# A change to a kernel

A Trainium2 kernel in raw Bass. Each change is traced through the code before it is run; then its result is given, and at the end why.

## The inputs

From the reference program:

~~~python
D_MODEL = 1024
BATCH = 1
SEQ = 1024
DEPTH = 1
HEAD_DIM = 64
RET_HEADS = 8
NSA_Q_HEADS = 8
NSA_KV_HEADS = 2
NSA_GROUP = NSA_Q_HEADS // NSA_KV_HEADS
RET_WIDTH = RET_HEADS * HEAD_DIM
NSA_WIDTH = NSA_Q_HEADS * HEAD_DIM
MIX_WIDTH = RET_WIDTH + NSA_WIDTH
KV_WIDTH = NSA_KV_HEADS * HEAD_DIM
RET_CHUNK = 128
RET_THETA = 10000.0
ROPE_THETA = 500000.0
ROPE_DIM = HEAD_DIM // 4
CMP_BLOCK = 32
CMP_STRIDE = 16
CMP_HIDDEN = 256
SEL_BLOCK = 64
SEL_TOPK = 16
WINDOW = 512
NSA_QBLOCK = 64
N_BRANCH = 3
D_FF = 2816
CONV_WIDTH = 3
PLE_DIM = 256
EPS = 1e-6
IN_SIZES = [RET_WIDTH, RET_WIDTH, RET_WIDTH, RET_WIDTH,
            NSA_WIDTH,
            KV_WIDTH, KV_WIDTH, KV_WIDTH, KV_WIDTH, KV_WIDTH, KV_WIDTH,
            NSA_Q_HEADS * N_BRANCH]
IN_WIDTH = int(sum(IN_SIZES))
IN_SPLITS = [int(v) for v in np.cumsum(IN_SIZES)[:-1]]
kernel_name = 'hymba_retnet_nsa_convffn_ple'
_drawn_inputs = setup_inputs
def setup_inputs(seed: int = 0) -> dict:
    key = jax.random.key(seed)
    ks = jax.random.split(key, 24)
    nrm = lambda k, shape, s: jax.random.normal(k, shape, jnp.float32) * s
    L = DEPTH
    inp = {}
    inp['x'] = nrm(ks[0], (BATCH, SEQ, D_MODEL), 1.0)
    inp['p'] = nrm(ks[1], (DEPTH, BATCH, SEQ, PLE_DIM), 1.0)
    offset = jax.random.randint(ks[2], (BATCH, 1), 0, 4096, dtype=jnp.int32)
    inp['positions'] = offset + jnp.arange(SEQ, dtype=jnp.int32)[None, :]
    inp['norm_mix_w'] = 1.0 + nrm(ks[3], (L, D_MODEL), 0.02)
    inp['w_in'] = nrm(ks[4], (L, D_MODEL, IN_WIDTH), D_MODEL ** -0.5)
    inp['ret_gn_w'] = 1.0 + nrm(ks[5], (L, RET_WIDTH), 0.02)
    inp['cmp_pos'] = nrm(ks[6], (L, CMP_BLOCK, HEAD_DIM), 0.02)
    inp['cmp_k_w1'] = nrm(ks[7], (L, CMP_BLOCK * HEAD_DIM, CMP_HIDDEN), (CMP_BLOCK * HEAD_DIM) ** -0.5)
    inp['cmp_k_w2'] = nrm(ks[8], (L, CMP_HIDDEN, HEAD_DIM), CMP_HIDDEN ** -0.5)
    inp['cmp_v_w1'] = nrm(ks[9], (L, CMP_BLOCK * HEAD_DIM, CMP_HIDDEN), (CMP_BLOCK * HEAD_DIM) ** -0.5)
    inp['cmp_v_w2'] = nrm(ks[10], (L, CMP_HIDDEN, HEAD_DIM), CMP_HIDDEN ** -0.5)
    inp['w_out'] = nrm(ks[11], (L, MIX_WIDTH, D_MODEL), MIX_WIDTH ** -0.5)
    inp['norm_ffn_w'] = 1.0 + nrm(ks[12], (L, D_MODEL), 0.02)
    inp['ffn_w_up'] = nrm(ks[13], (L, D_MODEL, 2 * D_FF), D_MODEL ** -0.5)
    inp['ffn_conv_w'] = nrm(ks[14], (L, CONV_WIDTH, D_FF), CONV_WIDTH ** -0.5)
    inp['ffn_conv_b'] = nrm(ks[15], (L, D_FF), 0.01)
    inp['ffn_w_down'] = nrm(ks[16], (L, D_FF, D_MODEL), D_FF ** -0.5)
    inp['ple_w'] = nrm(ks[17], (L, PLE_DIM, D_MODEL), PLE_DIM ** -0.5)
    inp['ple_gate_w'] = nrm(ks[18], (L, D_MODEL, D_MODEL), D_MODEL ** -0.5)
    inp['final_norm_w'] = 1.0 + nrm(ks[19], (D_MODEL,), 0.02)
    return inp
def setup_inputs(seed=0):
    import zlib
    import numpy as np
    out = dict(_drawn_inputs(seed))
    spreads = {}
    factors = {'norm_mix_w': 3.512,
     'ret_gn_w': 6.956,
     'cmp_pos': 57.99,
     'norm_ffn_w': 11.945,
     'ffn_conv_b': 32.301,
     'final_norm_w': 22.845,
     'p': 8.0,
     'ple_w': 8.0,
     'ple_gate_w': 8.0}
    for name, (base, spread) in spreads.items():
        noise = np.random.default_rng([zlib.crc32(name.encode()), seed]).standard_normal(out[name].shape)
        drawn = base * np.exp(spread * noise) if base else spread * noise
        out[name] = __import__('jax').numpy.asarray(drawn.astype(out[name].dtype))
    for name, factor in factors.items():
        out[name] = (out[name] * factor).astype(out[name].dtype)
    return out
~~~

## The kernel

This version passes the check below. Parts that the changes do not touch are left out, as marked.

~~~python
from contextlib import ExitStack
import numpy as np
import concourse.bass as bass
from concourse import mybir
ALU = mybir.AluOpType
ACT = mybir.ActivationFunctionType
AX_X = mybir.AxisListType.X
F32 = mybir.dt.float32
F32R = mybir.dt.float32r
BF16 = mybir.dt.bfloat16
I32 = mybir.dt.int32
P = 128
S = 1024
D = 1024
NT = S // P
# ... lines 16 to 18 left out
QH = 8
G = 2
RG = QH // G
CMP_BLOCK, CMP_STRIDE, CMP_HID = 32, 16, 256
NCMP = (S - CMP_BLOCK) // CMP_STRIDE + 1
CJ = CMP_BLOCK // 2
WIN_T = 4
# ... lines 26 to 30 left out
SCALE = HD ** -0.5
# ... lines 32 to 40 left out
DBG = {}
C_ID = 0
C_DIAG = C_ID + P
C_FAR = C_DIAG + P
C_CMP = C_FAR + P
C_DT = C_CMP + NT * HD
C_KD = C_DT + RH * P
C_QD = C_KD + RH
# ... lines 49 to 55 stand in the diff
    c[:, C_ID:C_ID + P] = p == f
    c[:, C_DIAG:C_DIAG + P] = np.where(f <= p, 0.0, MASKED)
    c[:, C_FAR:C_FAR + P] = np.where(f > p, 0.0, MASKED)
    n = np.arange(NCMP)[None, None, :]
    t = np.arange(NT)[None, :, None] * P + np.arange(P)[:, None, None]
    cm = np.zeros((P, NT, HD))
    cm[:, :, :NCMP] = np.where(n * CMP_STRIDE + CMP_BLOCK - 1 <= t, 0.0, MASKED)
    c[:, C_CMP:C_CMP + NT * HD] = cm.reshape(P, -1)
    log_g = np.log1p(-np.exp2(-5.0 - np.arange(RH)))
    for h in range(RH):
        c[:, C_DT + h * P:C_DT + (h + 1) * P] = np.where(f >= p, np.exp(np.maximum(f - p, 0) * log_g[h]), 0.0)
        c[:, C_KD + h] = np.exp((P - 1.0 - np.arange(P)) * log_g[h])
        c[:, C_QD + h] = np.exp((np.arange(P) + 1.0) * log_g[h])
        c[:, C_CD + h] = np.exp(P * log_g[h])
# ... lines 70 to 76 stand in the diff
    for _ in range(3):
        m = 2.0 ** (np.floor(np.log2(rest)) - 7)
        parts.append(float(np.floor(rest / m) * m))
        rest -= parts[-1]
    return parts + [float(np.float32(rest))]
class Region:
    def __init__(self, nc, at):
        self.nc, self.at = nc, at
# ... lines 85 to 89 left out
def build(nc, xt, x, pt, pos, cst_d, wmix_d, wffn_d, gnw, w_in, cpos, ck_w1, ck_w2, cv_w1, cv_w2,
          w_out, w_up, conv_d, w_down, ple_w, ple_gw, fnw, out):
    proj_d = nc.dram_tensor("proj_d", [S, 6 * CH + 2 * P], F32, **DBG).ap()
    reto_d = nc.dram_tensor("reto_d", [S, RH * HD], F32, **DBG).ap()
    ctx = ExitStack()
    with ctx:
        def sem(name):
            return ctx.enter_context(nc.semaphore(name))
# ... lines 98 to 101 left out
        cst = base.put("cst", [P, C_N], F32)
        ident_r = base.put("ident_r", [P, P], F32R)
        ident_b = base.put("ident_b", [P, P], BF16)
        masks_b = base.put("masks_b", [P, 2 * P + NT * HD], BF16)
        wmix = base.put("wmix", [P, NK], F32)
        gates = base.put("gates", [P, NT, QH, 3], F32)
        ident_f = cst[:, C_ID:C_ID + P]
        diag_b, far_b = masks_b[:, 0:P], masks_b[:, P:2 * P]
        cmp_b = masks_b[:, 2 * P:].rearrange("p (t n) -> p t n", t=NT)
        START = base.at
        r1 = Region(nc, START)
        xth = r1.put("xth", [P, NK, S], F32R)
        xtl = r1.put("xtl", [P, NK, S], F32R)
# ... lines 115 to 154 left out
        xraw = r.put("xraw", [P, XR, S], F32)
        xsq = r.put("xsq", [P, 2, S], F32)
        xacc = r.put("xacc", [P, S], F32)
# ... lines 158 to 167 left out
        nsah = a.put("nsah", [P, 4, S], F32R)
        nsal = a.put("nsal", [P, 4, S], F32R)
        reth = a.put("reth", [P, 4, S], F32R)
        retl = a.put("retl", [P, 4, S], F32R)
        OUT_AT = a.at
        aks = a.put("aks", [P, 2, G, S], F32R)
        akx = a.put("akx", [P, 2, G, S], F32R)
        av2 = a.put("av2", [P, 2, NT, G, 2 * HD], F32R)
        cks = a.put("cks", [P, G * NCMP + 2], F32R)
        ckx = a.put("ckx", [P, G * NCMP + 2], F32R)
        cv2 = a.put("cv2", [NCMP, G, 2 * HD], F32R)
        aro = a.put("aro", [P, 2, RH * HD], F32)
        PROB_AT = a.at
        NPR = S + (WIN_T + 1) * P + HD
        prob = a.put("prob", [P, 2, RG, NPR], F32)
# ... lines 183 to 187 left out
        aqr = a.put("aqr", [P, 2, RG * HD], F32)
        aq2 = a.put("aq2", [P, RG, 2, HD], F32R)
        aqt = a.put("aqt", [P, 2, 512], F32R)
        comb = a.put("comb", [P, 2, 2 * P], F32)
        mx = a.put("mx", [P, 4, 2], F32)
        nb = a.put("nb", [P, 4, 2], F32)
        den = a.put("den", [P, 4, 2], F32)
        rd = a.put("rd", [P, 4, 2], F32)
        rd2 = a.put("rd2", [P, 4, 2], F32)
# ... lines 197 to 201 left out
        kspl = b.put("kspl", [P, 2, NT, G, 2, HD], F32R)
        b = Region(nc, START)
        cw1 = b.put("cw1", [P, 2, CJ, CMP_HID], F32)
        cb = b.put("cb", [P, 2, CJ, G * NCMP], F32)
        chidT = b.put("chidT", [P, 2, 2, G * NCMP], F32)
        cw2 = b.put("cw2", [P, 2, 2, HD], F32)
        cposb = b.put("cposb", [P, CJ], F32)
        c2 = b.put("c2", [G * NCMP, 2 * HD], F32R)
# ... lines 210 to 221 left out
        hth = f.put("hth", [P, NK, S], F32R)
        htl = f.put("htl", [P, NK, S], F32R)
# ... lines 224 to 232 left out
        gate = f.put("gate", [P, S + 2], F32)
        act_ = f.put("act_", [P, S], F32)
        ffa = f.put("ffa", [P, S], F32)
        ffh = f.put("ffh", [P, 2, S], F32R)
        ffl = f.put("ffl", [P, 2, S], F32R)
# ... lines 238 to 246 left out
        sig = g.put("sig", [P, 2, CH], F32)
        pmul = g.put("pmul", [P, 2, CH], F32)
        ost = g.put("ost", [P, 2, D], F32)
        fwb = g.put("fwb", [P, D], F32)
        fst = g.put("fst", [P, 3, NT], F32)
        assert g.at >= f.at
        gwraw = g.put("gwraw", [P, RR, 2, CH], F32)
# ... lines 254 to 260 stand in the diff
        wh_done, wl_done, w_used = sem("wh_done"), sem("wl_done"), sem("w_used")
        pj_done, act_ev, dve_rd, dve_st = sem("pj_done"), sem("act_ev"), sem("dve_rd"), sem("dve_st")
        copy_ev = sem("copy_ev")
        store_s = sems("store", NST)
        dve_chain = sem("dve_chain")
        rin_s = sems("rin", 4)
        q2h_done, q2l_done, k2h_done, k2l_done = sem("q2h_done"), sem("q2l_done"), sem("k2h_done"), sem("k2l_done")
# ... lines 268 to 286 left out
        def slice_at(s, k):
            c, t = divmod(s, NT)
# ... lines 289 to 304 left out
        kt_done, cb_done, hid_done, gelu_done = sem("kt_done"), sem("cb_done"), sem("hid_done"), sem("gelu_done")
        ck_done, ckh_done, ckl_done, ckt_done, cks_done, ckx_done = (
            sem("ck_done"), sem("ckh_done"), sem("ckl_done"), sem("ckt_done"), sem("cks_done"), sem("ckx_done"))
        kh_done, kl_done, kk_done, aks_done, akx_done, akx2_done = (
            sem("kh_done"), sem("kl_done"), sem("kk_done"), sem("aks_done"), sem("akx_done"), sem("akx2_done"))
        aqr_in, aro_in = sems("aqr_in", 2), sems("aro_in", 2)
        aqh_done, aql_done = sem("aqh_done"), sem("aql_done")
# ... lines 312 to 317 stand in the diff
        hsq_done, hms_done, hrs_done, hs_done = sem("hsq_done"), sem("hms_done"), sem("hrs_done"), sem("hs_done")
        ht_full, ht_h, ht_l = sem("ht_full"), sem("ht_h"), sem("ht_l")
        wu_in, wd_in, taps_in = sems("wu_in", 2), sem("wd_in"), sems("taps_in", 2)
        wuh_done, wul_done, wdh_done, wdl_done = sem("wuh_done"), sem("wul_done"), sem("wdh_done"), sem("wdl_done")
        up_g, up_v, gate_ev, tap_done, conv_done, silu_done = (
            sem("up_g"), sem("up_v"), sem("gate_ev"), sem("tap_done"), sem("conv_done"), sem("silu_done"))
        ffa_done, ffh_done, ffl_done, dn_done, dn_add = sem("ffa_done"), sem("ffh_done"), sem("ffl_done"), sem("dn_done"), sem("dn_add")
# ... lines 325 to 330 left out
        NV = NT * G
        def key_tiles(v):
            t = v // G
            w0 = max(0, t - WIN_T)
            return ([(0, j, j * P, P) for j in range(t + 1)]
                    + [(1, j, S + (j - w0) * P, P) for j in range(w0, t + 1)]
                    + [(2, 0, S + (WIN_T + 1) * P, NCMP)])
        def plan_attention():
            per = 2 * RG
            slots = [[] for _ in range(per * (NV + 1) + 3)]
            for v in range(NV):
# ... lines 342 to 346 left out
                for j in range(n + 2):
                    if j < n:
                        tail.append(("turn_p", v, j))
# ... lines 350 to 353 left out
                slots[base + per - 1].append(("sum", v))
                slots[base + per].append(("combine", v))
                if v + 1 < NV:
                    slots[per * v].append(("split_q", v + 1))
                    slots[per * v + RG].append(("turn_q", v + 1))
            return slots
        slots = plan_attention()
# ... lines 361 to 367 stand in the diff
            same = [st for st in plan if st[0] == "turn_p" and whole(st) == kind]
            for n, st in enumerate(same):
                place_of[st] = n % ring
                freed_by[st] = outs_of[same[n - ring][1:]] + 1 if n >= ring else 0
        turn_list = sorted(turns_of, key=turns_of.get)
        NTR = 3
        def skip(st):
# ... lines 375 to 396 left out
        def _(sp):
            sp.dma_start(cst[:], cst_d).then_inc(cst_in, 16)
            sp.dma_start(wmix[:], wmix_d).then_inc(cst_in, 16)
            sp.dma_start(posi[:], pos).then_inc(cst_in, 16)
            def load_slice(j):
                if j >= RR:
                    sp.wait_ge(wl_done, j - RR + 1)
                c, k = divmod(j, NK)
# ... lines 405 to 438 left out
            def load_q(v):
                if v >= 2:
                    sp.wait_ge(aql_done, v - 1)
                t, g_ = divmod(v, G)
                at = 4 * CH + g_ * RG * HD
                sp.dma_start(aqr[:, v % 2], proj_d[t * P:(t + 1) * P, at:at + RG * HD]).then_inc(aqr_in[v % 2], 16)
# ... lines 445 to 448 left out
            for v in range(NV):
# ... lines 450 to 452 left out
            sp.wait_ge(qk_done, 2 * RG * NV)
            sp.dma_start(h[:], x.rearrange("(t p) d -> p t d", p=P)).then_inc(h_in, 16)
            sp.wait_ge(pv_done, len(outs_of))
            for j in range(2 * NK):
                if j >= RR:
                    sp.wait_ge(owl_done, j - RR + 1)
                half, k = divmod(j, NK)
# ... lines 460 to 480 left out
            for m in range(2 * NP_ + NK):
# ... lines 482 to 486 left out
                else:
                    half, k = divmod(2 * (m - 2 * NP_), NK)
# ... lines 489 to 497 left out
        def _(pool):
# ... lines 499 to 504 left out
            nc.gpsimd.tensor_tensor(rstd[:], ms[:], cst[:, C_HALF:C_HALF + NT], ALU.pow).then_inc(rstd_done, 1)
            def store(s):
                c, t = divmod(s, NT)
# ... lines 508 to 529 left out
            def ret_norm(r):
                pool.wait_ge(var_done, r + 1)
                nc.gpsimd.tensor_tensor(gst[:, 3], gst[:, 2], cst[:, C_HALF:C_HALF + RH], ALU.pow).then_inc(orstd_done, 1)
            def ret_store(r):
                pool.wait_ge(oout_done, r + 1)
                pool.dma_start(reto_d[r * P:(r + 1) * P, :], oout[:].rearrange("p a d -> p (a d)")).then_inc(reto_s, 16)
            def ret_load_next(r):
                ret_load(r + 1)
            table = {16: [(ret_load_next, ())], 36: [(ret_gate, ())], 43: [(ret_norm, ())], 48: [(ret_store, ())]}
            for s in range(NS + 1):
                for k in range(NK):
                    if k == 0 and s >= 1:
                        store(s - 1)
# ... lines 543 to 548 stand in the diff
                    .then_inc(hrs_done, 1)
            for t in range(NT):
                pool.wait_ge(fms_done, t + 1)
                nc.gpsimd.tensor_tensor(fst[:, 2, t:t + 1], fst[:, 1, t:t + 1], cst[:, C_HALF:C_HALF + 1], ALU.pow) \
                    .then_inc(frs_done, 1)
        @block.scalar
        def _(act):
            act.wait_ge(cst_in, 48)
            nc.scalar.activation(ident_r[:], ident_f, ACT.Copy).then_inc(cst_r, 1)
# ... lines 558 to 563 left out
            for k in range(NK):
                act.wait_ge(xt_in[k % XR], 16 * (k // XR + 1))
                nc.scalar.activation(xth[:, k], xraw[:, k % XR], ACT.Copy, scale=wmix[:, k:k + 1]).then_inc(xh_done, 1)
# ... lines 567 to 570 left out
            act.wait_ge(red_done, 1)
            nc.scalar.activation(tab[:, 1], red[:], ACT.Sin).then_inc(sin_done, 1)
            act.wait_ge(red_done, 2)
            nc.scalar.activation(tab[:, 0], red2[:], ACT.Sin).then_inc(sin_done, 1)
            def evac(s):
                c, t = divmod(s, NT)
# ... lines 577 to 583 left out
                if c in (4, 5):
                    nc.scalar.activation(dst, src, ACT.Copy, scale=by).then_inc(copy_ev, 1)
                elif c == 2:
                    nc.scalar.activation(dst, src, ACT.Copy, scale=by).then_inc(act_ev, 1)
                elif c == 3:
                    nc.scalar.activation(dst, src, ACT.Silu, scale=by).then_inc(act_ev, 1)
                else:
                    nc.scalar.activation(dst[:, 0:2 * P], src[:, 0:2 * P], ACT.Copy, scale=by)
                    nc.scalar.activation(gates[:, t].rearrange("p a b -> p (a b)"), src[:, 2 * P:2 * P + 3 * QH],
                                         ACT.Sigmoid, scale=by).then_inc(act_ev, 1)
# ... lines 594 to 663 left out
            gd = lambda ap: ap.rearrange("p t (g d) -> p t g d", g=G)
            for i in range(2):
                nc.scalar.activation(kspl[:, i, :, :, 0], gd(kraw[:, :, 1 + i]), ACT.Copy).then_inc(kh_done, 1)
            for e in range(8):
                br, g_, q4 = e // 4, e // 2 % 2, e % 2
                act.wait_ge(kk_done, e + 1)
                nc.scalar.activation(aks[:, br, g_, q4 * 512:(q4 + 1) * 512], ps[:, 4 + e % 2, :], ACT.Copy).then_inc(aks_done, 1)
                act.wait_ge(aks_done, e + 1)
                nc.scalar.activation(akx[HD:P, br, g_, q4 * 512:(q4 + 1) * 512],
                                     aks[0:HD, br, g_, q4 * 512:(q4 + 1) * 512].bitcast(F32), ACT.Copy).then_inc(akx_done, 1)
# ... lines 674 to 676 left out
            for i in range(2):
                act.wait_ge(hid_done, i + 1)
                nc.scalar.activation(chidT[:, i].rearrange("p b n -> p (b n)"), ps[:, 6 + i, 0:2 * G * NCMP], ACT.Gelu_apprx_tanh) \
                    .then_inc(gelu_done, 1)
            act.wait_ge(ck_done, 1)
            nc.scalar.activation(c2[:, 0:HD], ps[0:G * NCMP, 1, 0:HD], ACT.Copy)
            nc.scalar.activation(cv2[:, :, 0:HD], ps[0:NCMP, 1, P:2 * P].rearrange("p (g d) -> p g d", g=G), ACT.Copy) \
# ... lines 684 to 687 left out
            def q_split_high(st):
# ... lines 689 to 692 left out
                nc.scalar.activation(aq2[:, :, 0], aqr[:, v % 2].rearrange("p (r d) -> p r d", r=RG), ACT.Copy).then_inc(aqh_done, 1)
            def q_turned(st):
                v = st[1]
                act.wait_ge(tr_full, turns_of[st] + 1)
                if v >= 2:
                    act.wait_ge(qk_done, 2 * RG * (v - 1))
                nc.scalar.activation(aqt[:, v % 2], ps[:, turn_bank(st), :], ACT.Copy).then_inc(tr_h, 1)
            def exponentials(v, i):
# ... lines 701 to 706 stand in the diff
                m = n % 4
                if br == 0:
                    nc.scalar.activation(pr[:, 0:(t + 1) * P], s_[:, 0:(t + 1) * P], ACT.Exp, bias=nb[:, m, 0:1],
# ... lines 710 to 720 stand in the diff
                act.wait_ge(tr_full, turns_of[st] + 1)
                if freed_by[st]:
                    act.wait_ge(pv_done, freed_by[st])
                to = ptw[0:w, at] if whole(st) else pth[0:w, at]
                nc.scalar.activation(to, ps[0:w, turn_bank(st), :], ACT.Copy).then_inc(tr_h, 1)
            def ret_high(st):
                t = st[1]
                act.wait_ge(tr_full, turns_of[st] + 1)
# ... lines 729 to 739 left out
            def nsa_high(st):
                v = st[1]
                t, g_ = divmod(v, G)
                act.wait_ge(csum_done, v + 1)
                nc.scalar.activation(nsah[:, 2 * g_:2 * g_ + 2, t * P:(t + 1) * P],
# ... lines 745 to 747 left out
            for n, slot in enumerate(slots):
                for st in slot:
                    {"split_q": q_split_high, "turn_q": q_turned, "turn_p": p_high, "turn_ret": ret_high,
                     "sum": swap, "combine": nsa_high}.get(st[0], skip)(st)
                if n < 2 * RG * NV:
                    exponentials(*divmod(n, 2 * RG))
# ... lines 754 to 760 left out
            for n in range(OPS):
# ... lines 762 to 764 left out
                if n >= NT:
                    t = n - NT
                    act.wait_ge(op_add, n + 1)
                    nc.scalar.activation(hs[:, t], h[:, t], ACT.Square, accum_out=hst[:, 0, t:t + 1]).then_inc(hsq_done, 1)
            for e in range(2 * NT):
                t, q = divmod(e, 2)
# ... lines 771 to 784 left out
            def ffn_act(f, u, q, first, last=False):
# ... lines 786 to 790 left out
                nc.scalar.activation(gate[:, 2:S + 2], ps[:, 0:2, :].rearrange("p a n -> p (a n)"), ACT.Copy).then_inc(gate_ev, 1)
# ... lines 792 to 795 left out
                nc.scalar.activation(act_[:], gate[:, 2:S + 2], ACT.Identity, scale=taps[:, u, 2:3],
                                     bias=taps[:, u, 3:4]).then_inc(tap_done, 1)
# ... lines 798 to 820 left out
            def gt_high(e):
                t, q = divmod(e, 2)
# ... lines 823 to 825 left out
            def square_out(t):
# ... lines 827 to 829 left out
                nc.scalar.activation(ost[:, t % 2], h[:, t], ACT.Square, accum_out=fst[:, 0, t:t + 1]).then_inc(fsq_done, 1)
# ... lines 831 to 850 left out
        def _(pe):
# ... lines 852 to 858 left out
            def project(s, k):
                c, t = divmod(s, NT)
# ... lines 861 to 871 left out
                        pe.wait_ge(act_ev, act_steps(u + 1))
                tok = slice(t * P, (t + 1) * P)
                first, last = product(ps[:, s % 2, 0:n], (xth[:, k, tok], xtl[:, k, tok]),
                                      (wh[:, j % RW, 0:n], wl[:, j % RW, 0:n]), k == 0, k == NK - 1)
                if (t == NT - 1 and k > 0) or (t == 0 and k == 0 and s > 0):
                    first.then_inc(w_used, 1)
                if k == NK - 1:
# ... lines 879 to 885 stand in the diff
            def turn_q(r, f):
                n = 2 * r + f
                pe.wait_ge(q2l_done, r + 1)
                if n:
                    pe.wait_ge(qt_done, n)
                for i in range(4):
                    mm = transpose_r(ps[:, 2, i * P:(i + 1) * P], q2[:, 4 * f + i].rearrange("p a d -> p (a d)"))
# ... lines 893 to 917 left out
            def cross(r, f, heads):
# ... lines 919 to 924 left out
                for i in heads:
                    hd = 4 * f + i
                    out = ps[:, 6, hd * HD:(hd + 1) * HD]
                    nc.tensor.matmul(out, qt[:, i], sh[:, hd], start=True, stop=False)
                    mm = nc.tensor.matmul(out, qt[:, i], sl[:, hd], start=False, stop=True)
                if 3 in heads:
                    mm.then_inc(cr_done, 1)
            def state_sum(r, hd):
                if r == NT - 1:
                    return
                if hd == 0:
# ... lines 936 to 939 left out
                _, mm = product(ps[:, 5, hd * HD:(hd + 1) * HD],
                                (kdh[:, hd].rearrange("p a d -> p (a d)"), kdl[:, hd].rearrange("p a d -> p (a d)")),
                                (vh[:, hd], vl[:, hd]), True, True)
                if hd == RH - 1:
                    mm.then_inc(kv_done, 1)
            def intra(r, f, i):
# ... lines 946 to 950 left out
                hd = 4 * f + i
                _, mm = product(ps[:, 7, hd * HD:(hd + 1) * HD], (sth[:, i], stl[:, i]), (vh[:, hd], vl[:, hd]), True, True)
# ... lines 953 to 963 left out
            for hd, at in enumerate((6, 7, 8, 13, 14, 19, 20, 21)):
                table[at].append((state_sum, (hd,)))
            pe.wait_ge(cst_r, 1)
# ... lines 967 to 972 left out
            def transpose_f(out, in_, n=P):
                return nc.tensor.transpose(out, in_, ident_f[0:n, 0:n])
# ... lines 975 to 981 left out
            for e in range(8):
                br, g_, q4 = e // 4, e // 2 % 2, e % 2
                pe.wait_ge(kl_done, 1 + br)
                if e >= 2:
                    pe.wait_ge(aks_done, e - 1)
                for i in range(4):
                    mm = transpose_r(ps[:, 4 + e % 2, i * P:(i + 1) * P],
                                     kspl[:, br, 4 * q4 + i, g_].rearrange("p a d -> p (a d)"))
                mm.then_inc(kk_done, 1)
            for i in range(2):
                pe.wait_ge(comp_in[i], 32)
                pe.wait_ge(cb_done, i + 1)
                for half in range(2):
                    for j in range(CJ):
                        mm = nc.tensor.matmul(ps[:, 6 + i, half * G * NCMP:(half + 1) * G * NCMP],
# ... lines 997 to 1000 left out
            for j in range(2):
                nc.tensor.matmul(ps[0:G * NCMP, 1, 0:HD], chidT[:, 0, j], cw2[:, 0, j], start=(j == 0), stop=(j == 1))
            for g_ in range(G):
                for j in range(2):
                    mm = nc.tensor.matmul(ps[0:NCMP, 1, P + g_ * HD:P + (g_ + 1) * HD],
                                          chidT[:, 1, j, g_ * NCMP:(g_ + 1) * NCMP], cw2[:, 1, j], start=(j == 0), stop=(j == 1))
            mm.then_inc(ck_done, 1)
            pe.wait_ge(ckl_done, 1)
            nc.tensor.transpose(ps[:, 2, 0:G * NCMP].bitcast(F32R), c2[:], ident_r[0:G * NCMP, 0:G * NCMP]).then_inc(ckt_done, 1)
# ... lines 1010 to 1020 left out
            def q_turn(st):
                pe.wait_ge(aql_done, st[1] + 1)
                turn_free(st)
                for i in range(RG):
                    mm = transpose_r(ps[:, turn_bank(st), i * P:(i + 1) * P], aq2[:, i].rearrange("p a d -> p (a d)"))
                mm.then_inc(tr_full, 1)
            def qk(v, i):
                n, (t, g_), (r_, br) = 2 * RG * v + i, divmod(v, G), divmod(i, 2)
                pe.wait_ge(tr_h, turns_of["turn_q", v] + 1)
                if n >= 2:
                    pe.wait_ge(exp_done, n - 1)
                q_ = aqt[:, v % 2, r_ * P:(r_ + 1) * P]
                w0 = 0 if br == 0 else max(0, t - WIN_T)
                width = (t + 1 - w0) * P
                for c in range(0, width, 512):
                    w = min(512, width - c)
                    bank = 2 * br + c // 512
                    at = w0 * P + c
                    nc.tensor.matmul(ps[:, bank, 0:w], q_, aks[:, br, g_, at:at + w], start=True, stop=False)
                    masks = []
                    if br and t >= WIN_T and c == 0:
                        masks.append((0, far_b))
                    if c + w == width:
                        masks.append((w - P, diag_b))
                    mm = nc.tensor.matmul(ps[:, bank, 0:w], q_, akx[:, br, g_, at:at + w], start=False, stop=not masks)
                    for m, (off, mask) in enumerate(masks):
                        mm = nc.tensor.matmul(ps[:, bank, off:off + P], ident_b[:], mask, start=False, stop=(m == len(masks) - 1))
                if br:
                    sc_ = ps[:, 3, P:P + HD]
                    nc.tensor.matmul(sc_, q_, cks[:, g_ * NCMP:g_ * NCMP + HD], start=True, stop=False)
                    nc.tensor.matmul(sc_, q_, ckx[:, g_ * NCMP:g_ * NCMP + HD], start=False, stop=False)
                    mm = nc.tensor.matmul(sc_, ident_b[:], cmp_b[:, t], start=False, stop=True)
                mm.then_inc(qk_done, 1)
            def p_turn(st):
                v, j = st[1:]
                _, _, at, w = key_tiles(v)[j]
                pe.wait_ge(norm_done, 2 * RG * (v + 1))
                turn_free(st)
                for r_ in range(RG):
                    mm = transpose_f(ps[0:w, turn_bank(st), r_ * P:(r_ + 1) * P], prob[:, v % 2, r_, at:at + w])
                mm.then_inc(tr_full, 1)
            def pv(st):
                v, j = st[1:]
                tiles = key_tiles(v)
                br, kt, _, w = tiles[j]
                turn, g_ = ("turn_p", v, j), v % G
# ... lines 1067 to 1073 left out
                vals = cv2[:, g_] if br == 2 else av2[:, br, kt, g_]
# ... lines 1075 to 1091 left out
            for n, slot in enumerate(slots):
                for st in slot:
                    {"turn_q": q_turn, "turn_p": p_turn, "output": pv, "turn_ret": ret_turn}.get(st[0], skip)(st)
                if n + 1 < 2 * RG * NV:
                    qk(*divmod(n + 1, 2 * RG))
            pe.wait_ge(exp_done, 2 * RG * NV)
            pe.wait_ge(tr_l, low_of(len(turn_list)))
            pe.wait_ge(nsal_done, NV)
            for n in range(OPS):
                half, t = divmod(n, NT)
# ... lines 1102 to 1114 left out
            for e in range(2 * NT):
                t, q = divmod(e, 2)
# ... lines 1117 to 1119 left out
                else:
                    pe.wait_ge(csum_done, NV)
# ... lines 1122 to 1140 left out
            def down(f, u, o_, first):
                t, half = divmod(o_, 2)
# ... lines 1143 to 1179 left out
            for n in range(OPS):
                half, t = divmod(n, NT)
# ... lines 1182 to 1201 left out
        def _(dve):
            count = [0]
            def chain(ins):
                count[0] += 1
                ins.then_inc(dve_chain, 1)
                dve.wait_ge(dve_chain, count[0])
            def mark(ins):
                count[0] += 1
                ins.then_inc(dve_chain, 1)
# ... lines 1211 to 1218 stand in the diff
                nc.vector.tensor_tensor(wl[:, j % RW, 0:n], wraw[:, j % RR, 0:n],
                                        wh[:, j % RW, 0:n].bitcast(F32), ALU.subtract).then_inc(wl_done, 1)
            chain(nc.vector.tensor_copy(posf[:], posi[:]))
            chain(nc.vector.tensor_tensor(ang[:], bc(posf[:].rearrange("p (t o) -> p t o", o=1), [P, NT, NA]),
                                          bc(cst[:, C_INV:C_INV + NA].rearrange("p (o a) -> p o a", o=1), [P, NT, NA]),
                                          ALU.mult))
            chain(nc.vector.tensor_scalar(turns[:], ang[:], 1.0 / (2 * np.pi), MAGIC, ALU.mult, ALU.add))
            chain(nc.vector.tensor_scalar(turns[:], turns[:], -MAGIC, None, ALU.add))
            for part in two_pi_parts():
                chain(nc.vector.scalar_tensor_tensor(ang[:], turns[:], -part, ang[:], ALU.mult, ALU.add))
            nc.vector.tensor_scalar(red[:], ang[:], PI_IN, -PI_IN, ALU.min, ALU.max).then_inc(red_done, 1)
            dve.wait_ge(red_done, 1)
            chain(nc.vector.scalar_tensor_tensor(red2[:], red[:], -1.0, red[:], ALU.mult, ALU.max))
            nc.vector.tensor_scalar(red2[:], red2[:], -1.0, np.pi / 2, ALU.mult, ALU.add).then_inc(red_done, 1)
            for k in range(NK):
                dve.wait_ge(xh_done, k + 1)
                nc.vector.scalar_tensor_tensor(xtl[:, k], xraw[:, k % XR], wmix[:, k:k + 1], xth[:, k].bitcast(F32),
                                               ALU.mult, ALU.subtract).then_inc(xl_done, 1)
                split_w(k)
            dve.wait_ge(ss_done, 1)
            nc.vector.tensor_scalar(ms[:], ps[:, 4, 0:NT], 1.0 / D, EPS, ALU.mult, ALU.add).then_inc(ms_done, 1)
            dve.wait_ge(rstd_done, 1)
            dve.wait_ge(sin_done, 2)
            for i in range(2):
                chain(nc.vector.tensor_tensor(tab[:, i], tab[:, i], bc(rstd[:].rearrange("p (t o) -> p t o", o=1), [P, NT, NA]),
                                              ALU.mult))
            chain(nc.vector.tensor_scalar(tab[:, 2:4], tab[:, 0:2], SCALE, None, ALU.mult))
            def rope(s, src, dst, heads, half, cs):
# ... lines 1247 to 1253 left out
                nc.vector.tensor_tensor(A[:, :, 0], x1, wide(cos), ALU.mult)
                nc.vector.tensor_tensor(A[:, :, 1], x2, wide(cos), ALU.mult)
                nc.vector.tensor_tensor(B[:, :, 0], x2, wide(sin), ALU.mult)
                nc.vector.tensor_tensor(B[:, :, 1], x1, wide(sin), ALU.mult).then_inc(dve_rd, 1)
# ... lines 1258 to 1260 left out
            def evac(s):
                c, t = divmod(s, NT)
# ... lines 1263 to 1280 left out
            def per_head(at, n=HD):
                return bc(cst[:, at:at + RH].rearrange("p (a o) -> p a o", o=1), [P, RH, n])
# ... lines 1283 to 1291 left out
            def k_decay(r):
# ... lines 1293 to 1295 left out
                nc.vector.tensor_tensor(kd[:], heads(1), per_head(C_KD), ALU.mult).then_inc(kd_done, 1)
# ... lines 1297 to 1308 left out
            def decay(r, f):
# ... lines 1310 to 1313 left out
                nc.vector.tensor_tensor(sd[:].rearrange("p a d -> p (a d)"), ps[:, 4, :],
                                        cst[:, C_DT + 4 * f * P:C_DT + 4 * (f + 1) * P], ALU.mult).then_inc(sd_done, 1)
# ... lines 1316 to 1319 left out
            def state(r):
# ... lines 1321 to 1326 left out
                else:
                    dve.wait_ge(sl_done, r)
                    chain(nc.vector.tensor_tensor(stt[:], stf[:], per_head(C_CD), ALU.mult))
# ... lines 1330 to 1335 left out
            def o_read(r):
                dve.wait_ge(in_done, 2 * r + 2)
                intra = ps[:, 7, :].rearrange("p (a d) -> p a d", a=RH)
                if r:
                    dve.wait_ge(oout_done, r)
                    dve.wait_ge(cr_done, 2 * r)
                    chain(nc.vector.tensor_tensor(osq[:], ps[:, 6, :].rearrange("p (a d) -> p a d", a=RH),
                                                  per_head(C_QD), ALU.mult))
# ... lines 1344 to 1346 left out
            def o_center(r):
                dve.wait_ge(oread, r + 1)
                chain(nc.vector.reduce_sum(gst[:, 0], oc[:], AX_X))
                chain(nc.vector.tensor_scalar(gst[:, 1], gst[:, 0], 1.0 / HD, None, ALU.mult))
                nc.vector.tensor_tensor(oc[:], oc[:], bc(gst[:, 1].rearrange("p (a o) -> p a o", o=1), [P, RH, HD]),
                                        ALU.subtract).then_inc(osub_done, 1)
            def o_var(r):
                dve.wait_ge(osq_done, r + 1)
                chain(nc.vector.reduce_sum(gst[:, 0], osq[:], AX_X))
                nc.vector.tensor_scalar(gst[:, 2], gst[:, 0], 1.0 / HD, EPS, ALU.mult, ALU.add).then_inc(var_done, 1)
            def o_out(r):
# ... lines 1358 to 1361 left out
                chain(nc.vector.tensor_tensor(oc[:], oc[:], bc(gst[:, 3].rearrange("p (a o) -> p a o", o=1), [P, RH, HD]),
                                              ALU.mult))
                chain(nc.vector.tensor_tensor(oc[:], oc[:], gnb[:].rearrange("p (a d) -> p a d", a=RH), ALU.mult))
                nc.vector.tensor_tensor(oout[:], oc[:], heads(3), ALU.mult).then_inc(oout_done, 1)
# ... lines 1366 to 1380 left out
            gd = lambda ap: ap.rearrange("p t (g d) -> p t g d", g=G)
# ... lines 1382 to 1385 left out
            for i in range(2):
                dve.wait_ge(kt_done, i + 1)
                for g_ in range(G):
                    src = ps[g_ * HD:(g_ + 1) * HD, 2 * i:2 * i + 2, :].rearrange("p a (m b c) -> p (a m) b c", b=8, c=2)
                    for par in range(2):
                        for q in range(2):
                            half = slice(par * HD, (par + 1) * HD)
                            ins = nc.vector.tensor_tensor(
                                cb[half, i, q * 8:(q + 1) * 8, g_ * NCMP:(g_ + 1) * NCMP],
                                src[:, q:q + NCMP, :, par].rearrange("p m b -> p b m"),
                                bc(cposb[half, q * 8:(q + 1) * 8].rearrange("p (b o) -> p b o", o=1), [HD, 8, NCMP]), ALU.add)
                ins.then_inc(cb_done, 1)
            for e in range(8):
                br, g_, q4 = e // 4, e // 2 % 2, e % 2
                dve.wait_ge(aks_done, e + 1)
                nc.vector.tensor_copy(akx[0:HD, br, g_, q4 * 512:(q4 + 1) * 512],
                                      aks[HD:P, br, g_, q4 * 512:(q4 + 1) * 512].bitcast(F32)).then_inc(akx2_done, 1)
# ... lines 1403 to 1406 left out
            low(c2[:, HD:], ps[0:G * NCMP, 1, 0:HD], c2[:, 0:HD])
            low(cv2[:, :, HD:], ps[0:NCMP, 1, P:2 * P].rearrange("p (g d) -> p g d", g=G), cv2[:, :, 0:HD]).then_inc(ckl_done, 1)
            dve.wait_ge(ckt_done, 1)
            nc.vector.memset(cks[:, G * NCMP:].bitcast(F32), 0.0)
            nc.vector.tensor_copy(cks[:, 0:G * NCMP], ps[:, 2, 0:G * NCMP]).then_inc(cks_done, 1)
            def q_split_low(st):
                v = st[1]
                dve.wait_ge(aqh_done, v + 1)
                low(aq2[:, :, 1], aqr[:, v % 2].rearrange("p (r d) -> p r d", r=RG), aq2[:, :, 0]).then_inc(aql_done, 1)
            def row_max(v, i):
                n, t, br = 2 * RG * v + i, v // G, i % 2
                dve.wait_ge(qk_done, n + 1)
                m = n % 4
                s_ = ps[:, 2 * br:2 * br + 2, :].rearrange("p a n -> p (a n)")
# ... lines 1421 to 1455 stand in the diff
                dve.wait_ge(tr_h, turns_of[st] + 1)
                low(ptl[0:w, at], ps[0:w, turn_bank(st), :], pth[0:w, at]).then_inc(tr_l, 1)
            def ret_low(st):
                t = st[1]
                dve.wait_ge(tr_h, turns_of[st] + 1)
                tok = slice(t * P, (t + 1) * P)
                low(retl[:, :, tok], ps[:, turn_bank(st), :].rearrange("p (k n) -> p k n", k=4), reth[:, :, tok]).then_inc(tr_l, 1)
# ... lines 1463 to 1471 left out
            def nsa_low(st):
                v = st[1]
                t, g_ = divmod(v, G)
                c_ = comb[:].rearrange("p c (a n) -> p c a n", a=2)
                dve.wait_ge(nsah_done, v + 1)
                tok = slice(t * P, (t + 1) * P)
                low(nsal[:, 2 * g_:2 * g_ + 2, tok], c_[:, 1], nsah[:, 2 * g_:2 * g_ + 2, tok]).then_inc(nsal_done, 1)
            q_split_low(("split_q", 0))
            for n, slot in enumerate(slots):
# ... lines 1481 to 1496 stand in the diff
                dve.wait_ge(owh_done, j + 1)
                low(owl[:, j % OWR], owraw[:, j % RR], owh[:, j % OWR]).then_inc(owl_done, 1)
            def stream_ms(t):
                dve.wait_ge(hsq_done, t + 1)
                nc.vector.tensor_scalar(hst[:, 1, t:t + 1], hst[:, 0, t:t + 1], 1.0 / D, EPS, ALU.mult, ALU.add).then_inc(hms_done, 1)
            def stream_norm(t):
                dve.wait_ge(hrs_done, t + 1)
                nc.vector.scalar_tensor_tensor(hs[:, t], h[:, t], hst[:, 2, t:t + 1], wfb[:], ALU.mult, ALU.mult).then_inc(hs_done, 1)
# ... lines 1505 to 1507 left out
            for n in range(OPS + 2):
                half, t = divmod(n, NT)
# ... lines 1510 to 1522 left out
            for e in range(2 * NT):
                t, q = divmod(e, 2)
# ... lines 1525 to 1535 left out
            def down_add(f, o_):
                t, half = divmod(o_, 2)
# ... lines 1538 to 1540 left out
            def ffn_dve(f, u, q, first, last=False):
# ... lines 1542 to 1544 left out
                nc.vector.scalar_tensor_tensor(act_[:], gate[:, 1:S + 1], taps[:, u, 1:2], act_[:], ALU.mult, ALU.add).then_inc(conv_mid, 1)
                dve.wait_ge(conv_mid, f + 1)
                nc.vector.scalar_tensor_tensor(act_[:], gate[:, 0:S], taps[:, u, 0:1], act_[:], ALU.mult, ALU.add).then_inc(conv_done, 1)
# ... lines 1548 to 1554 left out
                nc.vector.tensor_tensor(ffa[:], act_[:], ps[:, 2:4, :].rearrange("p a n -> p (a n)"), ALU.mult).then_inc(ffa_done, 1)
# ... lines 1556 to 1574 left out
            def gt_low(e):
                t, q = divmod(e, 2)
# ... lines 1577 to 1580 left out
            def final_ms(t):
                dve.wait_ge(fsq_done, t + 1)
                nc.vector.tensor_scalar(fst[:, 1, t:t + 1], fst[:, 0, t:t + 1], 1.0 / D, EPS, ALU.mult, ALU.add).then_inc(fms_done, 1)
            def final_norm(t):
                dve.wait_ge(frs_done, t + 1)
                nc.vector.scalar_tensor_tensor(ost[:, t % 2], h[:, t], fst[:, 2, t:t + 1], fwb[:], ALU.mult, ALU.mult).then_inc(fin_done, 1)
# ... lines 1587 to 1590 left out
            for n in range(OPS + 3):
                half, t = divmod(n, NT)
# ... lines 1593 to 1598 left out
                if n < OPS:
# ... lines 1600 to 1602 left out
                    nc.vector.tensor_tensor(pmul[:, n % 2], sig[:, n % 2], ps[:, 2 + n % 2, :], ALU.mult).then_inc(pmul_done, 1)
# ... lines 1604 to 1612 left out
def laid_out(i):
# ... lines 1614 to 1618 left out
    kv = lambda n: w[:, o + QH * HD + n * G * HD:o + QH * HD + (n + 1) * G * HD]
    cols = [w[:, n * CH:(n + 1) * CH] for n in range(5)]
    cols.append(np.concatenate([kv(0), kv(2), kv(4), kv(1)], 1))
    cols.append(np.concatenate([kv(3), kv(5), w[:, o + QH * HD + 6 * G * HD:], np.zeros((D, CH - CW[6]), np.float32)], 1))
# ... lines 1623 to 1632 left out
def kernel(**inputs):
# ... lines 1634 to 1640 left out
    out = nc.dram_tensor("out", [S, D], F32, kind="ExternalOutput").ap()
    build(nc, **args, out=out)
    r = run_bass_kernel_spmd(nc, [arrays], core_ids=[0])
    return r.results[0]["out"].reshape(1, S, D)
~~~

## The check

Each version is built for the chip and then run in the instruction-level simulator with its race detector on. The run must end, and the outputs must be finite and agree with the reference within bounds. A version can fail by a data race, a semaphore race, a deadlock, NaN or inf, wrong values, a read of memory that it has not written, or a refusal by the build. The simulator fills memory that was never written with NaN and refuses most reads of bytes that still belong to an earlier tile.

## Change 1, to the kernel above

~~~diff
--- before.py
+++ after.py
@@ -49,7 +49,8 @@
 C_CD = C_QD + RH
 C_INV = C_CD + RH
 C_HALF = C_INV + NA
-C_N = C_HALF + NT
+C_NEG = C_HALF + NT
+C_N = C_NEG + 2
 def constants():
     c = np.zeros((P, C_N), np.float32)
     p, f = np.arange(P)[:, None], np.arange(P)[None, :]
@@ -70,7 +71,8 @@
     for at, half, theta in ((0, ROPE_R, 10000.0), (ROPE_R, ROPE_N, 500000.0)):
         e = -np.arange(half, dtype=np.float32) / np.float32(half)
         c[:, C_INV + at:C_INV + at + half] = np.power(np.float32(theta), e)
-    c[:, C_HALF:] = -0.5
+    c[:, C_HALF:C_NEG] = -0.5
+    c[:, C_NEG:] = -1.0
     return c
 def two_pi_parts():
     rest, parts = 2 * np.pi, []
@@ -254,7 +256,7 @@
         assert g.at <= 229344, g.at
         cst_in = sem("cst_in")
         xt_in, w_in_s = sems("xt_in", XR), sems("w_in", RR)
-        cst_r, cst_m = sem("cst_r"), sem("cst_m")
+        cst_r = sem("cst_r")
         xh_done, sq_done, xl_done = sem("xh_done"), sem("sq_done"), sem("xl_done")
         acc_done, ss_done, ms_done, rstd_done = sem("acc_done"), sem("ss_done"), sem("ms_done"), sem("rstd_done")
         red_done, sin_done = sem("red_done"), sem("sin_done")
@@ -312,6 +314,7 @@
         tr_full, tr_h, tr_l = sem("tr_full"), sem("tr_h"), sem("tr_l")
         qk_done, nb_done, exp_done, norm_done, pv_done = (
             sem("qk_done"), sem("nb_done"), sem("exp_done"), sem("norm_done"), sem("pv_done"))
+        guard_done, inv_done, G0 = red_done, sin_done, 2
         swap_done, csum_done, nsah_done, nsal_done = sem("swap_done"), sem("csum_done"), sem("nsah_done"), sem("nsal_done")
         h_in, wfb_in = sem("h_in"), sem("wfb_in")
         owh_done, owl_done, ow_used, op_done, op_add = sem("owh_done"), sem("owl_done"), sem("ow_used"), sem("op_done"), sem("op_add")
@@ -361,7 +364,7 @@
         plan = [("split_q", 0), ("turn_q", 0)] + [st for slot in slots for st in slot]
         turns_of = {st: n for n, st in enumerate(st for st in plan if st[0].startswith("turn"))}
         def whole(st):
-            return st[0] == "turn_p" and st[2] % 5 in (0, 2)
+            return st[0] == "turn_p" and st[2] % 5 == 0
         outs_of = {(v, j): n for n, (v, j) in enumerate(st[1:] for st in plan if st[0] == "output")}
         place_of, freed_by = {}, {}
         for kind, ring in ((False, NPT), (True, NPW)):
@@ -543,6 +546,31 @@
                     if s * NK + k == RET0 - 4:
                         ret_load(0)
                     ret_slots(s, k, table)
+            def weigh_sum(v, i):
+                n, w = 2 * RG * v + i, 1 + i % 2
+                m = n % 4
+                pool.wait_ge(exp_done, n + 1)
+                nc.gpsimd.tensor_scalar(rd[:, m, 0:w], den[:, m, 0:w], 1e-30, None, ALU.max).then_inc(guard_done, 1)
+                pool.wait_ge(guard_done, G0 + n + 1)
+                nc.gpsimd.tensor_tensor(rd2[:, m, 0:w], rd[:, m, 0:w], cst[:, C_NEG:C_NEG + w], ALU.pow).then_inc(inv_done, 1)
+            def normalize(v, i):
+                n, (t, g_), (r_, br) = 2 * RG * v + i, divmod(v, G), divmod(i, 2)
+                m, hd = n % 4, g_ * RG + r_
+                pool.wait_ge(inv_done, G0 + n + 1)
+                pr = prob[:, v % 2, r_]
+                if br == 0:
+                    p_ = pr[:, 0:(t + 1) * P]
+                    nc.gpsimd.tensor_scalar(p_, p_, rd2[:, m, 0:1], gates[:, t, hd, 1:2], ALU.mult, ALU.mult).then_inc(norm_done, 1)
+                else:
+                    width = (t - max(0, t - WIN_T) + 1) * P
+                    p_ = pr[:, S:S + width]
+                    nc.gpsimd.tensor_scalar(p_, p_, rd2[:, m, 1:2], gates[:, t, hd, 2:3], ALU.mult, ALU.mult)
+                    at = S + (WIN_T + 1) * P
+                    p_ = pr[:, at:at + NCMP]
+                    nc.gpsimd.tensor_scalar(p_, p_, rd2[:, m, 0:1], gates[:, t, hd, 0:1], ALU.mult, ALU.mult).then_inc(norm_done, 1)
+            for n in range(2 * RG * NV):
+                weigh_sum(*divmod(n, 2 * RG))
+                normalize(*divmod(n, 2 * RG))
             for t in range(NT):
                 pool.wait_ge(hms_done, t + 1)
                 nc.gpsimd.tensor_tensor(hst[:, 2, t:t + 1], hst[:, 1, t:t + 1], cst[:, C_HALF:C_HALF + 1], ALU.pow) \
@@ -701,6 +729,8 @@
                 n, t = 2 * RG * v + i, v // G
                 r_, br = divmod(i, 2)
                 act.wait_ge(nb_done, n + 1)
+                if n >= 4:
+                    act.wait_ge(guard_done, G0 + n - 3)
                 if v >= 2:
                     act.wait_ge(tr_full, turns_of["turn_p", v - 2, len(key_tiles(v - 2)) - 1] + 1)
                 s_, pr = ps[:, 2 * br:2 * br + 2, :].rearrange("p a n -> p (a n)"), prob[:, v % 2, r_]
@@ -710,11 +740,11 @@
                                          scale=SCALE, accum_out=den[:, m, 0:1]).then_inc(exp_done, 1)
                 else:
                     w = (t - max(0, t - WIN_T) + 1) * P
-                    nc.scalar.activation(pr[:, S:S + w], s_[:, 0:w], ACT.Exp, bias=nb[:, m, 0:1], scale=SCALE,
-                                         accum_out=den[:, m, 0:1])
+                    nc.scalar.activation(pr[:, S:S + w], s_[:, 0:w], ACT.Exp, bias=nb[:, m, 1:2], scale=SCALE,
+                                         accum_out=den[:, m, 1:2])
                     at = S + (WIN_T + 1) * P
-                    nc.scalar.activation(pr[:, at:at + NCMP], s_[:, 5 * P:5 * P + NCMP], ACT.Exp, bias=nb[:, m, 1:2],
-                                         scale=SCALE, accum_out=den[:, m, 1:2]).then_inc(exp_done, 1)
+                    nc.scalar.activation(pr[:, at:at + NCMP], s_[:, 5 * P:5 * P + NCMP], ACT.Exp, bias=nb[:, m, 0:1],
+                                         scale=SCALE, accum_out=den[:, m, 0:1]).then_inc(exp_done, 1)
             def p_high(st):
                 at = place_of[st]
                 w = key_tiles(st[1])[st[2]][3]
@@ -879,7 +909,7 @@
                     last.then_inc(pj_done, 1)
             def sum_squares():
                 pe.wait_ge(acc_done, NK - 1)
-                pe.wait_ge(cst_m, 1)
+                pe.wait_ge(dve_chain, 1)
                 for t in range(NT):
                     mm = nc.tensor.matmul(ps[:, 4, t:t + 1], xacc[:, t * P:(t + 1) * P], ones[:], start=True, stop=True)
                 mm.then_inc(ss_done, 1)
@@ -1211,8 +1241,8 @@
                 return count[0]
             dve.wait_ge(cst_in, 48)
             chain(nc.vector.memset(ones[:], 1.0))
-            nc.vector.tensor_copy(ident_b[:], ident_f).then_inc(cst_m, 1)
-            nc.vector.tensor_copy(masks_b[:], cst[:, C_DIAG:C_DT]).then_inc(cst_m, 1)
+            nc.vector.tensor_copy(ident_b[:], ident_f)
+            nc.vector.tensor_copy(masks_b[:], cst[:, C_DIAG:C_DT])
             def split_w(j):
                 dve.wait_ge(wh_done, j + 1)
                 n = CW[j // NK]
@@ -1421,35 +1451,12 @@
                 if br == 0:
                     return mark(nc.vector.reduce_max(mx[:, m, 0:1], s_[:, 0:(t + 1) * P], AX_X))
                 w = (t - max(0, t - WIN_T) + 1) * P
-                nc.vector.reduce_max(mx[:, m, 0:1], s_[:, 0:w], AX_X)
-                return mark(nc.vector.reduce_max(mx[:, m, 1:2], s_[:, 5 * P:5 * P + NCMP], AX_X))
+                nc.vector.reduce_max(mx[:, m, 1:2], s_[:, 0:w], AX_X)
+                return mark(nc.vector.reduce_max(mx[:, m, 0:1], s_[:, 5 * P:5 * P + NCMP], AX_X))
             def exp_bias(v, i, maxima):
                 m, w = (2 * RG * v + i) % 4, 1 + i % 2
                 dve.wait_ge(dve_chain, maxima)
                 nc.vector.tensor_scalar(nb[:, m, 0:w], mx[:, m, 0:w], FLOOR, -SCALE, ALU.max, ALU.mult).then_inc(nb_done, 1)
-            def guard_sum(v, i):
-                n, w = 2 * RG * v + i, 1 + i % 2
-                dve.wait_ge(exp_done, n + 1)
-                return mark(nc.vector.tensor_scalar(rd[:, n % 4, 0:w], den[:, n % 4, 0:w], 1e-30, None, ALU.max))
-            def invert_sum(v, i, guarded):
-                m, w = (2 * RG * v + i) % 4, 1 + i % 2
-                dve.wait_ge(dve_chain, guarded)
-                return mark(nc.vector.reciprocal(rd2[:, m, 0:w], rd[:, m, 0:w]))
-            def normalize(v, i, inverted):
-                n, (t, g_), (r_, br) = 2 * RG * v + i, divmod(v, G), divmod(i, 2)
-                m, hd = n % 4, g_ * RG + r_
-                dve.wait_ge(dve_chain, inverted)
-                pr = prob[:, v % 2, r_]
-                if br == 0:
-                    p_ = pr[:, 0:(t + 1) * P]
-                    nc.vector.tensor_scalar(p_, p_, rd2[:, m, 0:1], gates[:, t, hd, 1:2], ALU.mult, ALU.mult).then_inc(norm_done, 1)
-                else:
-                    width = (t - max(0, t - WIN_T) + 1) * P
-                    p_ = pr[:, S:S + width]
-                    nc.vector.tensor_scalar(p_, p_, rd2[:, m, 0:1], gates[:, t, hd, 2:3], ALU.mult, ALU.mult)
-                    at = S + (WIN_T + 1) * P
-                    p_ = pr[:, at:at + NCMP]
-                    nc.vector.tensor_scalar(p_, p_, rd2[:, m, 1:2], gates[:, t, hd, 0:1], ALU.mult, ALU.mult).then_inc(norm_done, 1)
             def p_low(st):
                 at = place_of[st]
                 w = key_tiles(st[1])[st[2]][3]
@@ -1481,16 +1488,9 @@
                 lows = [st for st in slot if st[0] in ("turn_p", "turn_ret") and not whole(st)]
                 if n < 2 * RG * NV:
                     maxima = row_max(*divmod(n, 2 * RG))
-                if 0 < n <= 2 * RG * NV:
-                    guarded = guard_sum(*divmod(n - 1, 2 * RG))
-                if n < 2 * RG * NV:
                     exp_bias(*divmod(n, 2 * RG), maxima)
-                if 0 < n <= 2 * RG * NV:
-                    inverted = invert_sum(*divmod(n - 1, 2 * RG), guarded)
                 for st in lows:
                     {"turn_p": p_low, "turn_ret": ret_low}[st[0]](st)
-                if 0 < n <= 2 * RG * NV:
-                    normalize(*divmod(n - 1, 2 * RG), inverted)
                 for st in slot:
                     {"split_q": q_split_low, "sum": add_parts, "combine": nsa_low}.get(st[0], skip)(st)
             def ow_low(j):
~~~

### Trace

**Step 1. Hunks in order.**
- Constants: `C_NEG = C_HALF + NT`, and `C_N` grows by two fp32 columns holding -1.0. `C_HALF:C_NEG` keeps -0.5.
- `cst_m` is deleted.
- `guard_done` and `inv_done` alias `red_done` and `sin_done`, with `G0 = 2`.
- `whole` is true only for `st[2] % 5 == 0`, which moves j%5 == 2 from ring `NPW` (`ptw`) to ring `NPT` (`pth`/`ptl`).
- Pool gains `weigh_sum` and `normalize` over n = 0..127 (2·RG·NV = 8·16). They touch `den`, `rd`, `rd2`, `prob`, `gates` and `cst`.
- ACT `exponentials` gains a wait on `guard_done`. For br = 1, window and compressed swap columns of `nb` and `den`.
- PE `sum_squares` waits on `dve_chain` instead of `cst_m`.
- DVE: the copies to `ident_b` and `masks_b` lose their increments, the `mx` columns swap, and `guard_sum`, `invert_sum` and `normalize` leave.

**Step 2. Constants and space.** `C_HALF` is 1984 (1944 + 40 if NA is the two rotary halves), so `C_NEG` = 1992 and `C_N` = 1994. Slices `C_HALF:C_HALF+NT` and `+RH` are 8 wide and end at `C_NEG`, so old pow exponents remain -0.5. `C_NEG:C_NEG + w` with w up to 2 stays inside. `masks_b` copies `C_DIAG:C_DT`, which did not move. `cst` grows 8 bytes per partition, perhaps 32 with padding. `assert g.at <= 229344` is close to the 224 KiB end, but most `put` lines are left out, so the total cannot be formed. A small risk stays open.

**Step 3. Does the lost `cst_m` uncover a read?** `sum_squares` reads `ones`, written by `chain(nc.vector.memset(ones[:], 1.0))`. That is the first increment of `dve_chain`, and `chain` makes DVE wait for 1 before anything later may increment, so value 1 can only be the memset. `ident_b` and `masks_b` are first read by PE in `qk`. Before that, `q_turn` waits `aql_done`, a DVE increment issued far later on the same queue. The Trainium skill's PSUM page calls the VectorE queue strict FIFO, and the start-up code also drains repeatedly through `chain`. The earlier `cst_m` wait of 1 never covered `masks_b`, so that read already hung on this later edge; `ident_b` now does too. `qk` also waits `tr_h`, behind `tr_full`, behind that `q_turn`. The reads are ordered.

**Step 4. Can the aliased semaphores satisfy a wrong wait?** `red_done` gets two DVE increments (values 1, 2) and `sin_done` two from ACT. Printed waits on them are `red_done` 1 and 2 on ACT, 1 on DVE, and `sin_done` 2 on DVE. Pool's first `guard_done` increment follows `exp_done` ≥ 1. That exp follows ACT's two waits in program order and `nb_done`, which DVE raises after its own waits. So start-up is over, both stand at 2, and Pool alone counts on: n = 0 gives 3 and waits `G0 + 0 + 1` = 3; n = 63 gives 66; n = 127 gives 130. No other increment can meet these waits.

**Step 5. Pool data flow.** Trip n = 0: wait `exp_done` 1, `rd[:,0,0:1]` from `den[:,0,0:1]`, wait 3, `rd2` = rd^-1, wait `inv_done` 3, scale `prob`. Trip n = 1: w = 2, both columns of `den` slot 1 come from the two ACT activations; `exp_done` sits on the second and ACT is FIFO. Trip n = 127: `exp_done` 128, slot 3. All operands lie in SBUF, so Pool's lack of PSUM access does not matter. The two pointer scalars `rd2` and `gates` are both F32. `gates` came from ACT long before any exp, and `cst` is already read by Pool in the `rstd` pow. The Pool warning concerns partitions another core wrote; every access here is lane to same lane, and the RAW pairs have semaphore waits besides.

**Step 6. Slot reuse, m = n % 4.**
- `den`: exp n waits `G0 + n - 3`; for n = 4 that is 3, meaning guard 0 has read slot 0. For n = 127 it is 126, guard 123. Closed.
- `rd` and `rd2`: `weigh_sum(4)` overwrites what trip 0 read; Pool is in order, and trips 1 to 3 each waited on later Pool completions.
- `nb`: DVE used to wait `exp_done` in `guard_sum`; that wait is gone. `exp_bias(n)` now follows `qk_done` n+1, and `qk(n)` waits `exp_done` n-1, so exps through n-2 are finished, past n-4.
- `mx`: the reader n-4 precedes `nb_done`, which those exps waited for.

**Step 7. Column swap.** For br = 1: `mx` 1 is window and 0 compressed; `exp_bias` is columnwise; exp uses `nb` 1 with `den` 1 for the window and 0 for compressed; `normalize` uses `rd2` 1 with `gates` 2:3, and `rd2` 0 with `gates` 0:1. All agree. A fully masked compressed row has a sum of about 0; the guard gives 1e-30, pow 1e30, times zero probabilities: finite, as a reciprocal would be.

**Step 8. Consumers of `prob`.** `p_turn` waits `norm_done` 2·RG·(v+1) = 8 for v = 0. Pool increments once per n, on the last instruction of br = 1, the earlier one being ahead in each core's order. The exp of v ≥ 2 overwrites `prob` after `tr_full` of the last turn of v-2, itself behind `norm_done`. Closed.

**Step 9. Deadlock?** Exp n needs guard n-4, which needs exp n-4 only. Pool waits solely on ACT and itself in the loop. PE's `p_turn` for v = 0 needs n = 7, whose exp ACT issues after slot 7's items. The last loop trip leaves 128 in `norm_done`, and Pool then goes to `hms_done`, which comes later on the other engines.

**Step 10. The `whole` change.** Split tiles now run j = 1, 2, 3, 4, 6 instead of 1, 3, 4, 6. `place_of`, `freed_by` and DVE's `lows` all derive from `whole`. `NPT` and the output spacing are left out. The loop `range(n + 2)` suggests outputs trail by two: with a ring of 3, turn 4 reuses the place of j = 1, whose output goes before it. Even with 2, turn 3 would need output 1, next on PE after turn 3, and that output needs only earlier copies. `p_low` still waits `tr_h` after the freed place is rewritten by ACT, and that wait follows `pv_done`. `low_of` is not printed but must already count splits.

**Step 11. Later overlays.** The `h` load follows `qk_done` 128, while Pool may still use `rd2` and `prob`; DVE used the same bytes equally late before, and ACT's last exp writes `den` and `prob` after that point. Loads behind `pv_done` are behind all `norm_done`.

**Step 12. Weighing.** No printed line yields a fault. The riskiest new access is ACT's rewrite of `den` while Pool reads it, closed by `act.wait_ge(guard_done, G0 + n - 3)`. What remains is the unseen ring size and the space total. The forecast is a pass.

Verdict before the run: it passes the check (chance of passing: 83 in 100).

### Result

The version passed the check.

## Why change 1 passed

A near version failed with a data race:

~~~text
RaceCondition: Single-core race (core 0)
WRITE(den_120) without proper synchronization with prior op READ(den_120) which is Pool instruction #118, but this WRITE is only synchronized with Pool instructions through #114.
Prior Instruction I-784 :  PL TensorScalarPtr wait:S[exp_done]>=1 out=[dt.float32@rd_121_set:[[8, 128], [1, 1]]] in=[dt.float32@den_120_set:[[8, 128], [1, 1]], 0.000000000000000000000000000001] op0=AluOpType.max reverse0=False op1=AluOpType.bypass reverse1=False apply_transpose=False is_tensor_scalar_addr=False is_scalar_tensor_tensor=False is_tensor_tensor_scan=False negate_second_output=False  update:S[red_done]++1
[cut]
~~~

From that version to this one:

~~~diff
--- before.py
+++ after.py
@@ -730,4 +730,6 @@
                 r_, br = divmod(i, 2)
                 act.wait_ge(nb_done, n + 1)
+                if n >= 4:
+                    act.wait_ge(guard_done, G0 + n - 3)
                 if v >= 2:
                     act.wait_ge(tr_full, turns_of["turn_p", v - 2, len(key_tiles(v - 2)) - 1] + 1)
~~~

The place most likely to break is the reuse of `den`. Slot m = n % 4 is written by ACT's exp n through `accum_out` and was last read by the guard of n - 4.

Before the change, DVE ran `guard_sum` itself, ahead of the next `exp_bias` in its own order. ACT's `act.wait_ge(nb_done, n + 1)` therefore also meant that the old slot had been read. The guard is now Pool's `weigh_sum`, and `nb_done` no longer means that the guard of n - 4 has read the slot.

The added line `act.wait_ge(guard_done, G0 + n - 3)` restores the edge. For n = 4 it waits for 3, the value left by Pool's n = 0 guard on top of the two start-up increments.

The near version lacks only that wait. Its message names the reader: the Pool `max` that waits `exp_done`>=1, reads `den` and increments `red_done`, which is `guard_done` for n = 0. The write is synchronized with Pool only through #114, while the read is #118. The writing instruction is not printed; it is likely exp 4, the first reuse of slot 0. The `tr_full` wait begins at v = 2 and orders against v - 2, so it cannot cover n - 4.

The rule comes from the message: an overwrite must be ordered after the other engine's prior read.

On a chip. No chip run of this version is shown, and a pass in the simulator leaves that open.

The trace in hindsight. The forecast was right. Step 6 decided it: `den` reuse is closed by the `guard_done` wait, with 3 at n = 4 and 126 at n = 127, both correct on recount. Step 12 named the same access as the riskiest, and the near version failed there.

Step 2's space total, step 10's ring sizes, output spacing and `low_of`, and step 11's overlays rested on left-out lines. The result settles that the build accepts the space and that the simulator finds no race in those places.

To carry over. To carry over: when a reader of a rotating buffer moves to another engine, check whether the writer's existing wait covered that read only through the old engine's program order; if so, the writer must again be ordered after the new reader's completion, slot by slot, by a wait on it as here or through another engine's wait on it.
